# A change to a kernel

A Trainium2 kernel in Tile. Each change is traced through the code before it is run; then its result is given, and at the end why.

## The reference

~~~python
import math
import jax, jax.numpy as jnp
from jax import lax
import numpy as np
D_MODEL = 2048
BATCH = 1
SEQ = 512
DEPTH = 1
CHUNK = 64
GDN_HEAD_DIM = 128
GDN_WIDTH = D_MODEL // 2
GDN_HEADS = GDN_WIDTH // GDN_HEAD_DIM
SC_WIDTH = D_MODEL - GDN_WIDTH
GDN_CONV = 4
SC_CONV = 3
FFN_CONV = 3
N_MEM = 256
XATTN_HEADS = 4
XATTN_HEAD_DIM = D_MODEL // XATTN_HEADS
D_FF = ((8 * D_MODEL // 3 + 255) // 256) * 256
N_MIX_IN = 4 * GDN_WIDTH + 2 * GDN_HEADS + 3 * SC_WIDTH
EPS = 1e-6
kernel_name = 'hybrid_gdn_shortconv_memxattn_convffn'
def rmsnorm(x, w):
    xf = x.astype(jnp.float32)
    y = xf * lax.rsqrt(jnp.mean(xf * xf, axis=-1, keepdims=True) + EPS)
    return (y * w.astype(jnp.float32)).astype(x.dtype)
def l2norm(x):
    return x * lax.rsqrt(jnp.sum(x * x, axis=-1, keepdims=True) + EPS)
def causal_dwconv(x, w):
    K = w.shape[0]
    S = x.shape[1]
    w = w.astype(x.dtype)
    xp = jnp.pad(x, ((0, 0), (K - 1, 0), (0, 0)))
    y = xp[:, 0:S] * w[0]
    for j in range(1, K):
        y = y + xp[:, j:j + S] * w[j]
    return y
def gated_delta_rule(q, k, v, g, beta):
    Bsz, S, H, DK = q.shape
    DV = v.shape[-1]
    N = S // CHUNK
    def to_chunks(t):
        t = t.reshape((Bsz, N, CHUNK, H) + t.shape[3:])
        return jnp.moveaxis(t, 3, 1)
    q, k, v, g, beta = (to_chunks(t) for t in (q, k, v, g, beta))
    q = q * (DK ** -0.5)
    g = jnp.cumsum(g, axis=-1)
    causal = jnp.tril(jnp.ones((CHUNK, CHUNK), dtype=bool))
    strict = jnp.tril(jnp.ones((CHUNK, CHUNK), dtype=bool), k=-1)
    decay = jnp.exp(jnp.where(causal, g[..., :, None] - g[..., None, :], -jnp.inf))
    k_beta = k * beta[..., None]
    a_strict = jnp.where(strict, jnp.einsum('bhncd,bhnmd->bhncm', k_beta, k) * decay, 0.0)
    eye = jnp.eye(CHUNK, dtype=jnp.float32)
    rhs = jnp.concatenate([v * beta[..., None], k_beta * jnp.exp(g)[..., None]], axis=-1)
    sol = lax.linalg.triangular_solve(eye + a_strict, rhs, left_side=True, lower=True,
                                      unit_diagonal=True)
    u, w = sol[..., :DV], sol[..., DV:]
    attn = jnp.einsum('bhncd,bhnmd->bhncm', q, k) * decay
    q_dec = q * jnp.exp(g)[..., None]
    g_last = g[..., -1]
    k_dec = k * jnp.exp(g_last[..., None] - g)[..., None]
    def step(state, xs):
        q_i, k_i, u_i, w_i, attn_i, gl_i = xs
        v_new = u_i - jnp.einsum('bhcd,bhde->bhce', w_i, state)
        o_i = (jnp.einsum('bhcd,bhde->bhce', q_i, state)
               + jnp.einsum('bhcm,bhme->bhce', attn_i, v_new))
        state = (state * jnp.exp(gl_i)[..., None, None]
                 + jnp.einsum('bhcd,bhce->bhde', k_i, v_new))
        return state, o_i
    xs = tuple(jnp.moveaxis(t, 2, 0) for t in (q_dec, k_dec, u, w, attn, g_last))
    state0 = jnp.zeros((Bsz, H, DK, DV), jnp.float32)
    _, o = lax.scan(step, state0, xs)
    return jnp.transpose(o, (1, 0, 3, 2, 4)).reshape(Bsz, S, H, DV)
def gdn_group(proj, conv_w, a_log, dt_bias, out_gain):
    Bsz, S, _ = proj.shape
    W, H, Dh = GDN_WIDTH, GDN_HEADS, GDN_HEAD_DIM
    qkv = jax.nn.silu(causal_dwconv(proj[..., :3 * W], conv_w)).astype(jnp.float32)
    q = l2norm(qkv[..., :W].reshape(Bsz, S, H, Dh))
    k = l2norm(qkv[..., W:2 * W].reshape(Bsz, S, H, Dh))
    v = qkv[..., 2 * W:].reshape(Bsz, S, H, Dh)
    z = proj[..., 3 * W:4 * W].reshape(Bsz, S, H, Dh)
    b_raw = proj[..., 4 * W:4 * W + H].astype(jnp.float32)
    a_raw = proj[..., 4 * W + H:4 * W + 2 * H].astype(jnp.float32)
    beta = jax.nn.sigmoid(b_raw)
    g = -jnp.exp(a_log.astype(jnp.float32)) * jax.nn.softplus(a_raw + dt_bias.astype(jnp.float32))
    o = gated_delta_rule(q, k, v, g, beta)
    o = rmsnorm(o, out_gain).astype(proj.dtype) * jax.nn.silu(z)
    return o.reshape(Bsz, S, W)
def shortconv_group(proj, conv_w):
    off = 4 * GDN_WIDTH + 2 * GDN_HEADS
    b_gate = proj[..., off:off + SC_WIDTH]
    c_gate = proj[..., off + SC_WIDTH:off + 2 * SC_WIDTH]
    h = proj[..., off + 2 * SC_WIDTH:off + 3 * SC_WIDTH]
    return b_gate * causal_dwconv(c_gate * h, conv_w)
def memory_xattn(h, mem_n, w_q, w_k, w_v, w_o):
    Bsz, S, _ = h.shape
    q = (h @ w_q).reshape(Bsz, S, XATTN_HEADS, XATTN_HEAD_DIM)
    k = (mem_n @ w_k).reshape(Bsz, N_MEM, XATTN_HEADS, XATTN_HEAD_DIM)
    v = (mem_n @ w_v).reshape(Bsz, N_MEM, XATTN_HEADS, XATTN_HEAD_DIM)
    s = jnp.einsum('bshd,bmhd->bhsm', q, k).astype(jnp.float32) * (XATTN_HEAD_DIM ** -0.5)
    p = jax.nn.softmax(s, axis=-1).astype(v.dtype)
    o = jnp.einsum('bhsm,bmhd->bshd', p, v).reshape(Bsz, S, D_MODEL)
    return o @ w_o
def conv_ffn(h, w_up, conv_w, w_down):
    u = causal_dwconv(h @ w_up, conv_w)
    gate, up = u[..., :D_FF], u[..., D_FF:]
    return (jax.nn.silu(gate) * up) @ w_down
def setup_inputs(seed: int = 0) -> dict:
    key = jax.random.key(seed)
    ks = jax.random.split(key, 24)
    L, D = DEPTH, D_MODEL
    out_scale = (3 * DEPTH) ** -0.5
    def normal(k, shape, std):
        return jax.random.normal(k, shape, jnp.float32) * std
    def gain(k, shape):
        return 1.0 + normal(k, shape, 0.02)
    dt = jnp.exp(jax.random.uniform(ks[6], (L, GDN_HEADS), jnp.float32,
                                    math.log(1e-3), math.log(1e-1)))
    return {
        'x': normal(ks[0], (BATCH, SEQ, D), 1.0),
        'mem': normal(ks[1], (BATCH, N_MEM, D), 1.0),
        'mix_norm': gain(ks[2], (L, D)),
        'w_mix_in': normal(ks[3], (L, D, N_MIX_IN), D ** -0.5),
        'gdn_conv': normal(ks[4], (L, GDN_CONV, 3 * GDN_WIDTH), GDN_CONV ** -0.5),
        'gdn_a_log': jnp.log(jax.random.uniform(ks[5], (L, GDN_HEADS), jnp.float32, 1.0, 16.0)),
        'gdn_dt_bias': dt + jnp.log(-jnp.expm1(-dt)),
        'gdn_out_norm': gain(ks[7], (L, GDN_HEAD_DIM)),
        'sc_conv': normal(ks[8], (L, SC_CONV, SC_WIDTH), SC_CONV ** -0.5),
        'w_mix_out': normal(ks[9], (L, D, D), D ** -0.5 * out_scale),
        'xattn_norm': gain(ks[10], (L, D)),
        'mem_norm': gain(ks[11], (L, D)),
        'w_xq': normal(ks[12], (L, D, D), D ** -0.5),
        'w_xk': normal(ks[13], (L, D, D), D ** -0.5),
        'w_xv': normal(ks[14], (L, D, D), D ** -0.5),
        'w_xo': normal(ks[15], (L, D, D), D ** -0.5 * out_scale),
        'ffn_norm': gain(ks[16], (L, D)),
        'w_ffn_up': normal(ks[17], (L, D, 2 * D_FF), D ** -0.5),
        'ffn_conv': normal(ks[18], (L, FFN_CONV, 2 * D_FF), FFN_CONV ** -0.5),
        'w_ffn_down': normal(ks[19], (L, D_FF, D), D_FF ** -0.5 * out_scale),
        'final_norm': gain(ks[20], (D,)),
    }
def reference(x, mem, mix_norm, w_mix_in, gdn_conv, gdn_a_log, gdn_dt_bias, gdn_out_norm,
              sc_conv, w_mix_out, xattn_norm, mem_norm, w_xq, w_xk, w_xv, w_xo,
              ffn_norm, w_ffn_up, ffn_conv, w_ffn_down, final_norm):
    for l in range(DEPTH):
        h = rmsnorm(x, mix_norm[l])
        proj = h @ w_mix_in[l]
        y_gdn = gdn_group(proj, gdn_conv[l], gdn_a_log[l], gdn_dt_bias[l], gdn_out_norm[l])
        y_sc = shortconv_group(proj, sc_conv[l])
        x = x + jnp.concatenate([y_gdn, y_sc], axis=-1) @ w_mix_out[l]
        h = rmsnorm(x, xattn_norm[l])
        mem_n = rmsnorm(mem, mem_norm[l])
        x = x + memory_xattn(h, mem_n, w_xq[l], w_xk[l], w_xv[l], w_xo[l])
        h = rmsnorm(x, ffn_norm[l])
        x = x + conv_ffn(h, w_ffn_up[l], ffn_conv[l], w_ffn_down[l])
    return rmsnorm(x, final_norm)
_drawn_inputs = setup_inputs
def setup_inputs(seed=0):
    import zlib
    import numpy as np
    out = dict(_drawn_inputs(seed))
    spreads = {}
    factors = {'mix_norm': 3.627,
     'gdn_out_norm': 24.706,
     'xattn_norm': 8.0,
     'mem_norm': 8.0,
     'ffn_norm': 21.286,
     'final_norm': 8.252}
    for name, (base, spread) in spreads.items():
        noise = np.random.default_rng([zlib.crc32(name.encode()), seed]).standard_normal(out[name].shape)
        drawn = base * np.exp(spread * noise) if base else spread * noise
        out[name] = __import__('jax').numpy.asarray(drawn.astype(out[name].dtype))
    for name, factor in factors.items():
        out[name] = (out[name] * factor).astype(out[name].dtype)
    return out
~~~

## The kernel

This version passes the check below.

~~~python
from contextlib import ExitStack
import numpy as np
import concourse.bass as bass
import concourse.tile as tile
from concourse import mybir
from concourse._compat import with_exitstack
F32 = mybir.dt.float32
F32R = mybir.dt.float32r
AF = mybir.ActivationFunctionType
ALU = mybir.AluOpType
AX = mybir.AxisListType
P = 128
S = 512
D = 2048
KT = D // P
H = 8
NMEM = 256
XH = 4
XD = D // XH
DFF = 5632
NF = DFF // P
FC = 4
EPS = 1e-6
NEG = -1.0e30
B = 32
NB = P // B
G = 8
CB = B // G
C_MIXN, C_XN, C_MEMN, C_FFNN, C_FINN = 0, 16, 32, 48, 64
C_GCONV = 80
C_SCONV = C_GCONV + 24 * 4
C_FCONV = C_SCONV + 8 * 3
C_GAIN = C_FCONV + 88 * 3
C_ALOG = C_GAIN + 1
C_DTB = C_ALOG + 8
NCOL = C_DTB + 8
M_ID, M_U, M_ADDU, M_STRU, M_BLK = range(5)
NMASK = 5
def masks():
    r = np.arange(P)
    row, col = r[:, None], r[None, :]
    out = np.zeros((P, NMASK, P), np.float32)
    out[:, M_ID] = row == col
    out[:, M_U] = row <= col
    out[:, M_ADDU] = np.where(row <= col, 0.0, NEG)
    out[:, M_STRU] = row < col
    out[:, M_BLK] = row // B == col // B
    return out
def identities():
    out = np.zeros((4 * NB, G, CB, B), np.float32)
    for c in range(B):
        out[:, c // CB, c % CB, c] = 1.0
    return out.reshape(P, CB, B)
@with_exitstack
def trunk(ctx: ExitStack, tc: tile.TileContext, g):
    nc = tc.nc
    cpool = ctx.enter_context(tc.tile_pool(name="cpool", bufs=1))
    tp = ctx.enter_context(tc.tile_pool(name="tp", bufs=66))
    wp = ctx.enter_context(tc.tile_pool(name="wp", bufs=4))
    sp = ctx.enter_context(tc.tile_pool(name="sp", bufs=2))
    psm = ctx.enter_context(tc.tile_pool(name="psm", bufs=3, space=bass.MemoryType.PSUM))
    psg = ctx.enter_context(tc.tile_pool(name="psg", bufs=5, space=bass.MemoryType.PSUM))
    dpool = ctx.enter_context(tc.tile_pool(name="dpool", bufs=1, space=bass.MemoryType.DRAM))
    wk_d = dpool.tile([KT, P, XH * NMEM], F32, tag="wk_d", name="wk_d")
    mo_d = dpool.tile([2 * XH, P, D], F32, tag="mo_d", name="mo_d")
    x1_d = dpool.tile([KT, P, S], F32, tag="x1_d", name="x1_d")
    nd_d = [dpool.tile([4, NB, B, B], F32, tag=f"nd_d{i}", name=f"nd_d{i}") for i in range(2)]
    xd_d = [dpool.tile([4, NB, B, B], F32, tag=f"xd_d{i}", name=f"xd_d{i}") for i in range(2)]
    y_d = dpool.tile([H, P, S], F32, tag="y_d", name="y_d")
    gc_d = dpool.tile([4, H, P], F32, tag="gc_d", name="gc_d")
    uid = [0]
    def nm(s):
        uid[0] += 1
        return f"{s}_{uid[0]}"
    def T(s, dt=F32):
        return tp.tile([P, S], dt, tag="t", name=nm(s))
    def PM(s="pm"):
        return psm.tile([P, S], F32, tag="pm", name=nm(s))
    def PG(s="pg"):
        return psg.tile([P, S], F32, tag="pg", name=nm(s))
    def v4(ap):
        return ap.rearrange("p (j c) -> p j c", j=4)
    def f(ap):
        return ap.bitcast(F32)
    def bc(ap, n):
        return ap.unsqueeze(2).broadcast_to([P, ap.shape[1], n])
    cols = cpool.tile([P, NCOL], F32, tag="cols", name="cols")
    nc.sync.dma_start(cols, g["cols"])
    mk = cpool.tile([P, NMASK, P], F32, tag="mk", name="mk")
    ones = cpool.tile([P, P], F32, tag="ones", name="ones")
    nc.vector.memset(ones, 1.0)
    onesr = cpool.tile([P, P], F32R, tag="onesr", name="onesr")
    nc.vector.tensor_copy(onesr, ones)
    def col(c, n=1):
        return cols[:, c : c + n]
    def mrep(i):
        return mk[:, i : i + 1, :].broadcast_to([P, 4, P])
    cst = cpool.tile([P, 4], F32, tag="cst", name="cst")
    nc.vector.memset(cst[:, 0:1], EPS)
    nc.scalar.copy(cst[:, 2:3], cst[:, 0:1])
    nc.vector.memset(cst[:, 1:2], 128.0 * EPS * 4.0 * EPS)
    hgain = cpool.tile([P, 1], F32, tag="hgain", name="hgain")
    nc.vector.tensor_scalar(hgain, col(C_GAIN), 0.5, None, op0=ALU.mult)
    def wpiece(src):
        st = wp.tile([P, 1024], F32, tag="wst", name=nm("wst"), bufs=3)
        shape = list(src.shape)
        stv = st
        if len(shape) == 3:
            stv = st.rearrange("p (a b) -> p a b", a=shape[1])
        nc.sync.dma_start(stv, src)
        hi = wp.tile([P, 1024], F32R, tag="whi", name=nm("whi"))
        lo = wp.tile([P, 1024], F32R, tag="wlo", name=nm("wlo"))
        nc.scalar.copy(hi, st)
        nc.vector.tensor_tensor(lo, st, f(hi), op=ALU.subtract)
        return hi, lo
    def split(t, s):
        th, tl = T(s + "h", F32R), T(s + "l", F32R)
        nc.scalar.copy(th, t)
        nc.vector.tensor_tensor(tl, t, f(th), op=ALU.subtract)
        return th, tl
    def mm3(ps, wh, wl, xh, xl, first, last):
        nc.tensor.matmul(ps, wh, xh, start=first, stop=False)
        nc.tensor.matmul(ps, wh, xl, start=False, stop=False)
        nc.tensor.matmul(ps, wl, xh, start=False, stop=last)
    def proj(src, xs, ps, kt=KT, per=8, ready=None):
        for i in range(kt // per):
            hi, lo = ready[i] if ready else wpiece(src(i))
            for k in range(per):
                kk = i * per + k
                xh, xl = xs[kk]
                mm3(ps, hi[:, k * P : (k + 1) * P], lo[:, k * P : (k + 1) * P], xh, xl, kk == 0, kk == kt - 1)
    clock = [0.0]
    chains = []
    def weave(chain, wait):
        chains.append([chain, clock[0] + wait])
    def tick(cost):
        clock[0] += cost
        for c in list(chains):
            if c[1] <= clock[0]:
                held = next(c[0], None)
                if held is None:
                    chains.remove(c)
                else:
                    clock[0] += held[0]
                    c[1] = clock[0] + held[1]
    tiles = []
    for h in range(H):
        tiles += [4 * h + t for t in range(4)]
    for i in range(8):
        tiles += [32 + t * 8 + i for t in (1, 2, 0)]
    order = [(t, i) for t in tiles for i in range(2)]
    ahead = []
    def wproj(ps, xs):
        for i in range(2):
            while order and len(ahead) < 2:
                ahead.append(wpiece(g["w_mix"][order.pop(0)]))
            hi, lo = ahead.pop(0)
            for k in range(8):
                kk = i * 8 + k
                mm3(ps, hi[:, k * P : (k + 1) * P], lo[:, k * P : (k + 1) * P], *xs[kk], kk == 0, kk == KT - 1)
                tick(0.65)
    def rsqrt(ms, ps, scale, bias):
        n = ms.shape[1]
        def tmp(s2):
            if n >= 256:
                return T(s2)[:, :n]
            return sp.tile([P, n], F32, tag=f"rs{n}{s2}", name=nm(s2))
        y = tmp("rsy")
        nc.scalar.activation(y, ps, AF.Ln, scale=scale, bias=bias)
        nc.scalar.activation(y, y, AF.Exp, scale=-0.5)
        t = tmp("rst")
        nc.vector.tensor_tensor(t, y, y, op=ALU.mult)
        nc.vector.scalar_tensor_tensor(t, t, -0.5, ms, op0=ALU.mult, op1=ALU.mult)
        nc.vector.scalar_tensor_tensor(y, t, 1.5, y, op0=ALU.add, op1=ALU.mult)
        return y
    def rstd(ps, ms):
        nc.vector.tensor_scalar(ms, ps, 1.0 / D, EPS, op0=ALU.mult, op1=ALU.add)
        return rsqrt(ms, ps, 1.0 / D, cst[:, 0:1])
    def rstd_rows(accs):
        n = accs[0].shape[1]
        ps = PM("psn")[:, :n]
        for i, acc in enumerate(accs):
            nc.tensor.matmul(ps, ones, acc, start=i == 0, stop=i == len(accs) - 1)
        return rstd(ps, T("ms")[:, :n])
    def add_squares(acc, x, first):
        if first:
            nc.scalar.activation(acc, x, AF.Square)
        else:
            sq = T("sq")[:, : x.shape[1]]
            nc.scalar.activation(sq, x, AF.Square)
            nc.gpsimd.tensor_tensor(acc, acc, sq, op=ALU.add)
    macc = cpool.tile([P, S], F32, tag="macc", name="macc")
    mws, m2s = [], []
    early = {}
    for i in range(KT // 2):
        m2 = T("mem")
        nc.scalar.dma_start(m2.rearrange("p (k m) -> p k m", k=2), g["mem"][2 * i : 2 * i + 2].rearrange("k p m -> p k m"))
        m2s.append(m2)
    with tc.manual_schedule(engines={mybir.EngineType.Activation, mybir.EngineType.DVE, mybir.EngineType.SP}):
        for i in range(KT // 2):
            if i in (0, 2):
                early[0, i // 2] = wpiece(g["w_xk"][0, i // 2])
            mh, ml = T("mwh", F32R), T("mwl", F32R)
            for k in range(2):
                sl = slice(k * NMEM, (k + 1) * NMEM)
                c = col(C_MEMN + 2 * i + k)
                nc.scalar.activation(mh[:, sl], m2s[i][:, sl], AF.Identity, scale=c)
                nc.vector.scalar_tensor_tensor(ml[:, sl], m2s[i][:, sl], c, f(mh)[:, sl], op0=ALU.mult, op1=ALU.subtract)
                mws.append((mh[:, sl], ml[:, sl]))
    rmem = cpool.tile([P, 2, NMEM], F32, tag="rmem", name="rmem")
    def mem_norm():
        for i in range(KT // 2):
            add_squares(macc, m2s[i], i == 0)
        rmem_t = rstd_rows([macc[:, :NMEM], macc[:, NMEM:]])
        for k in range(2):
            nc.vector.tensor_copy(rmem[:, k, :], rmem_t)
    def mem_proj(w, then=None):
        out = []
        for n2 in range(KT // 2):
            ps = PM("psk")
            for q in range(2):
                first = [early[0, i] for i in range(2)] if then and n2 == 0 and q == 0 else None
                proj(lambda i: w[2 * n2 + q, i], mws, ps[:, q * NMEM : (q + 1) * NMEM], ready=first)
            if then and n2 == 0:
                then()
            t = T("kt")
            nc.vector.tensor_tensor(t.rearrange("p (q m) -> p q m", q=2), ps.rearrange("p (q m) -> p q m", q=2), rmem, op=ALU.mult)
            th, tl = T("kth", F32R), T("ktl", F32R)
            nc.scalar.copy(th, t)
            nc.vector.tensor_tensor(tl, t, f(th), op=ALU.subtract)
            for q in range(2):
                out.append((th[:, q * NMEM : (q + 1) * NMEM], tl[:, q * NMEM : (q + 1) * NMEM]))
        return out
    kts = mem_proj(g["w_xk"], mem_norm)
    nc.sync.dma_start(mk, g["masks"])
    ident = mk[:, M_ID, :]
    idb = cpool.tile([P, CB, B], F32, tag="idb", name="idb")
    nc.sync.dma_start(idb, g["idb"])
    xacc = cpool.tile([P, S], F32, tag="xacc", name="xacc")
    xts = []
    for i in range(KT):
        xt = T("x0")
        nc.gpsimd.dma_start(xt, g["x"][i])
        add_squares(xacc, xt, i == 0)
        xts.append(xt)
        wkt = [T("wka"), T("wkb")]
        for q in range(2):
            hi, lo = wpiece(g["w_xq"][i, q])
            ps = PG("pswk")
            for hh in range(2):
                for k in range(4):
                    kk = (2 * q + hh) * 4 + k
                    kl = hh * 4 + k
                    mm3(ps[:, hh * NMEM : (hh + 1) * NMEM], hi[:, kl * P : (kl + 1) * P], lo[:, kl * P : (kl + 1) * P], kts[kk][0], kts[kk][1], k == 0, k == 3)
            nc.scalar.activation(wkt[q], ps, AF.Identity, scale=col(C_XN + i))
            nc.scalar.dma_start(wk_d[i][:, q * S : (q + 1) * S], wkt[q])
    vts = mem_proj(g["w_xv"])
    NG = 2 * H
    wba = T("wba")[:, : KT * NG].rearrange("p (k n) -> p k n", k=KT)
    nc.sync.dma_start(wba, g["w_ba"])
    wb = T("wbs", F32R).rearrange("p (k n) -> p k n", k=KT)
    nc.scalar.copy(wb[:, :, 0:NG], wba)
    nc.vector.tensor_tensor(wb[:, :, NG:], wba, f(wb[:, :, 0:NG]), op=ALU.subtract)
    r0 = rstd_rows([xacc])
    hs = []
    for hd in range(XH):
        for ng in range(4):
            while len(hs) < min(KT, (hd * 4 + ng + 1) * KT // 13 + 1):
                i = len(hs)
                nc.vector.scalar_tensor_tensor(xts[i], xts[i], col(C_MIXN + i), r0, op0=ALU.mult, op1=ALU.mult)
                hs.append(split(xts[i], "h"))
            pss = [PG("psmo") for _ in range(2)]
            for q in range(2):
                hi, lo = wpiece(g["w_xo"][hd, ng, q])
                for mt in range(2):
                    for k in range(2):
                        kk = q * 2 + k
                        vh, vl = vts[hd * 4 + kk]
                        msl = slice(mt * P, (mt + 1) * P)
                        wsl = slice(k * S, (k + 1) * S)
                        nc.tensor.matmul(pss[mt], vh[:, msl], hi[:, wsl], start=kk == 0, stop=False)
                        nc.tensor.matmul(pss[mt], vh[:, msl], lo[:, wsl], start=False, stop=False)
                        nc.tensor.matmul(pss[mt], vl[:, msl], hi[:, wsl], start=False, stop=kk == 3)
            for mt in range(2):
                mt_t = T("mo")
                nc.scalar.copy(mt_t, pss[mt])
                nc.scalar.dma_start(mo_d[2 * hd + mt][:, ng * S : (ng + 1) * S], mt_t)
    def C32(s):
        return cpool.tile([P, 4, H], F32, tag=s, name=s)
    def rep4(ap):
        return ap.unsqueeze(1).broadcast_to([P, 4, H])
    beta, gr, tmp1 = C32("beta"), C32("gr"), C32("tmp1")
    gc, gl, kd, egl = C32("gc"), C32("gl"), C32("kd"), C32("egl")
    def gates(ps):
        rows = T("rows")[: 4 * H]
        nc.scalar.copy(rows, ps[: 4 * H])
        yield 0, 1.5
        pst = PG("psbt")
        for j in range(4):
            nc.tensor.transpose(pst[:, j * 4 * H : (j + 1) * 4 * H], rows[:, j * P : (j + 1) * P], ident[: 4 * H, : 4 * H])
        bat2 = cpool.tile([P, 4, 4 * H], F32, tag="bat2", name="bat2")
        nc.vector.tensor_copy(bat2, pst[:, : 16 * H].rearrange("p (j n) -> p j n", j=4))
        bat = cpool.tile([P, 4, 2 * H], F32, tag="bat", name="bat")
        nc.vector.tensor_tensor(bat, bat2[:, :, : 2 * H], bat2[:, :, 2 * H :], op=ALU.add)
        nc.scalar.activation(beta, bat[:, :, 0:8], AF.Exp, scale=-1.0)
        nc.vector.tensor_scalar(beta, beta, 1.0, None, op0=ALU.add)
        nc.vector.reciprocal(beta, beta)
        nc.vector.tensor_tensor(gr, bat[:, :, 8:16], rep4(col(C_DTB, 8)), op=ALU.add)
        nc.vector.scalar_tensor_tensor(tmp1, gr, -1.0, gr, op0=ALU.mult, op1=ALU.max)
        nc.scalar.activation(tmp1, tmp1, AF.Exp, scale=-1.0)
        nc.scalar.activation(tmp1, tmp1, AF.Ln, bias=1.0)
        nc.vector.scalar_tensor_tensor(gr, gr, 0.0, tmp1, op0=ALU.max, op1=ALU.add)
        na = cpool.tile([P, H], F32, tag="na", name="na")
        nc.scalar.activation(na, col(C_ALOG, 8), AF.Exp)
        nc.vector.scalar_tensor_tensor(gr, gr, -1.0, rep4(na), op0=ALU.mult, op1=ALU.mult)
        yield 0.9, 8.0
        psc = PG("psgc")
        gr2 = gr.rearrange("p j h -> p (j h)")
        nc.tensor.matmul(psc[:, 0:32], mk[:, M_U, :], gr2, start=True, stop=True)
        nc.tensor.matmul(psc[:, 32:64], ones, gr2, start=True, stop=True)
        nc.vector.tensor_copy(gc.rearrange("p j h -> p (j h)"), psc[:, 0:32])
        nc.vector.tensor_copy(gl.rearrange("p j h -> p (j h)"), psc[:, 32:64])
        nc.vector.tensor_tensor(kd, gl, gc, op=ALU.subtract)
        nc.scalar.activation(kd, kd, AF.Exp)
        nc.scalar.activation(egl, gl, AF.Exp)
        yield 0.9, 1.5
        psg_t = PG("psgt")
        nc.tensor.transpose(psg_t[0:32, 0:P], gc.rearrange("p j h -> p (j h)"), ident)
        gct = cpool.tile([32, P], F32, tag="gct", name="gct")
        nc.scalar.copy(gct, psg_t[0:32, 0:P])
        nc.gpsimd.dma_start(gc_d.rearrange("j h c -> (j h) c"), gct)
        yield 0.2, 0
    psba = PM("psba")
    for k in range(KT):
        nc.tensor.matmul(psba[: 2 * NG], wb[:, k], hs[k][0], start=k == 0, stop=False)
        nc.tensor.matmul(psba[:NG], wb[:, k, 0:NG], hs[k][1], start=False, stop=k == KT - 1)
    weave(gates(psba), 0)
    def conv(ps, acc, c, taps):
        nc.scalar.activation(acc, ps, AF.Identity, scale=col(c + taps - 1))
        for i in range(1, taps):
            nc.vector.scalar_tensor_tensor(acc[:, i:], ps[:, : S - i], col(c + taps - 1 - i), acc[:, i:], op0=ALU.mult, op1=ALU.add)
    ys = [None] * KT
    def qkvz(h):
        out = []
        for t in range(3):
            ps = PM("psq")
            wproj(ps, hs)
            acc = T("cv")
            conv(ps, acc, C_GCONV + (t * 8 + h) * 4, 4)
            th = T("th")
            nc.scalar.activation(th, acc, AF.Tanh, scale=0.5)
            nc.vector.scalar_tensor_tensor(acc, th, 1.0, acc, op0=ALU.add, op1=ALU.mult)
            out.append(acc)
        z = T("z")
        weave(delta(h, *out, z), 6.0)
        ps = PM("psz")
        wproj(ps, hs)
        nc.scalar.activation(z, ps, AF.Tanh, scale=0.5)
        nc.vector.scalar_tensor_tensor(z, z, 1.0, ps, op0=ALU.add, op1=ALU.mult)
    def four(ps, lhs, rhs):
        for j in range(4):
            nc.tensor.matmul(v4(ps)[:, j], lhs(j), rhs(j), start=True, stop=True)
    def delta(h, q, k, v, z):
        q4, k4, v4_ = v4(q), v4(k), v4(v)
        gb = T("gb")
        nc.gpsimd.dma_start(v4(gb), gc_d[:, h, :].unsqueeze(0).broadcast_to([P, 4, P]))
        dt = T("dt")
        for j in range(4):
            nc.vector.scalar_tensor_tensor(v4(dt)[:, j], v4(gb)[:, j], gc[:, j, h : h + 1], mk[:, M_ADDU, :], op0=ALU.subtract, op1=ALU.add)
        nc.scalar.activation(dt, dt, AF.Exp)
        qd, ke = T("qd"), gb
        nc.scalar.activation(ke, gb, AF.Exp)
        nc.gpsimd.tensor_tensor(qd, ke, q, op=ALU.mult)
        nc.gpsimd.tensor_tensor(ke, ke, k, op=ALU.mult)
        dts = T("dts")
        nc.gpsimd.tensor_tensor(v4(dts), v4(dt), mrep(M_STRU), op=ALU.mult)
        pst = PG("pskt")
        for j in range(4):
            nc.tensor.transpose(v4(pst)[:, j], k4[:, j], ident)
        psk = PG("pskk")
        four(psk, lambda j: k4[:, j], lambda j: k4[:, j])
        yield 1.4, 1.0
        ss = sp.tile([P, 4], F32, tag="ss", name=nm("ss"))
        junk = T("junk")
        for j in range(4):
            nc.scalar.activation(v4(junk)[:, j], v4(pst)[:, j], AF.Square, accum_out=ss[:, j : j + 1])
        nc.vector.tensor_scalar(ss, ss, 4.0 * EPS, None, op0=ALU.add)
        bk = sp.tile([P, 4], F32, tag="bk", name=nm("bk"))
        nc.vector.reciprocal(bk, ss)
        nc.vector.tensor_tensor(bk, bk, beta[:, :, h], op=ALU.mult)
        nk = sp.tile([P, 4], F32, tag="nk", name=nm("nk"))
        nc.scalar.activation(nk, ss, AF.Ln, scale=0.25)
        nc.scalar.activation(nk, nk, AF.Exp, scale=0.5)
        kx = T("kx")
        nc.vector.tensor_tensor(v4(kx), v4(pst), bc(kd[:, :, h], P), op=ALU.mult)
        nt = T("nt")
        for j in range(4):
            nc.vector.scalar_tensor_tensor(v4(nt)[:, j], v4(psk)[:, j], bk[:, j : j + 1], v4(dts)[:, j], op0=ALU.mult, op1=ALU.mult)
        psq = PG("pskq")
        four(psq, lambda j: k4[:, j], lambda j: q4[:, j])
        psv = PG("psvt")
        for j in range(4):
            nc.tensor.transpose(v4(psv)[:, j], v4_[:, j], ident)
        nc.vector.tensor_tensor(dt, psq, dt, op=ALU.mult)
        at = dt
        nc.vector.tensor_tensor(v4(v), v4(psv), bc(nk, P), op=ALU.mult)
        yield 1.4, 2.5
        nd = T("nd")
        nc.vector.tensor_tensor(v4(nd), v4(nt), mrep(M_BLK), op=ALU.mult)
        ndc = T("ndc")[:, : 4 * B].rearrange("p (j c) -> p j c", j=4)
        nc.vector.tensor_reduce(ndc, v4(nd).rearrange("p j (b c) -> p j c b", c=B), axis=AX.X, op=ALU.add)
        nc.sync.dma_start(nd_d[h % 2].rearrange("j b r c -> (b r) j c"), ndc)
        ab = []
        for i in range(2):
            t = T("ab")
            src = nd_d[h % 2][:, :, i * B // 2 : (i + 1) * B // 2, :].rearrange("j b r c -> (j b) (r c)")
            nc.sync.dma_start(t, src.unsqueeze(1).broadcast_to([4 * NB, G, B * B // 2]))
            ab.append(t.rearrange("p (r c) -> p r c", c=B))
        x = T("xb")[:, : CB * B].rearrange("p (c r) -> p c r", c=CB)
        nc.gpsimd.tensor_copy(x, idb)
        tm = T("tm")
        yield 0, 12.0
        for m in range(B - 1):
            r = B - 1 - m
            t = tm[:, : r * CB].rearrange("p (c i) -> p c i", c=CB)
            am = ab[m // (B // 2)][:, m % (B // 2), m + 1 :].unsqueeze(1).broadcast_to([P, CB, r])
            nc.vector.tensor_tensor(t, am, x[:, :, m : m + 1].broadcast_to([P, CB, r]), op=ALU.mult)
            nc.vector.tensor_tensor(x[:, :, m + 1 :], x[:, :, m + 1 :], t, op=ALU.subtract)
            if m % 3 == 2:
                yield 0, 2.5
        nc.sync.dma_start(xd_d[h % 2].rearrange("j b (g c) r -> (j b g) c r", g=G), x)
        xd = T("xd")[:, : 4 * B].rearrange("p (j r) -> p j r", j=4)
        nc.sync.dma_start(xd, xd_d[h % 2].rearrange("j b c r -> (b c) j r"))
        pt = T("pt")
        blk = mk[:, M_BLK, :].rearrange("p (b c) -> p b c", c=B).unsqueeze(1).broadcast_to([P, 4, NB, B])
        nc.vector.tensor_tensor(v4(pt).rearrange("p j (b c) -> p j b c", c=B), xd.unsqueeze(2).broadcast_to([P, 4, NB, B]), blk, op=ALU.mult)
        yield 0, 12.5
        psa = PG("psa")
        for j in range(4):
            nc.tensor.transpose(v4(psa)[:, j], v4(pt)[:, j], ident)
        bt = T("bt")
        nc.scalar.copy(bt, psa)
        yield 0.5, 4.5
        for s in (32, 64):
            pairs = [(slice(2 * i * s, (2 * i + 1) * s), slice((2 * i + 1) * s, (2 * i + 2) * s)) for i in range(P // (2 * s))]
            ps1 = PG("ps1")
            ww = T("ww")
            for ev, od in pairs:
                for j in range(4):
                    nc.tensor.matmul(v4(ps1)[od, j, ev], v4(nt)[ev, j, od], v4(bt)[ev, j, ev], start=True, stop=True)
                nc.scalar.copy(v4(ww)[od, :, ev], v4(ps1)[od, :, ev])
            yield 0.5, 2.8
            ps2 = PG("ps2")
            for ev, od in pairs:
                for j in range(4):
                    nc.tensor.matmul(v4(ps2)[ev, j, od], v4(ww)[od, j, ev], v4(pt)[od, j, od], start=True, stop=True)
            if s == 32:
                ev, od = pairs[0]
                for j in range(4):
                    nc.tensor.matmul(v4(ps2)[od, j, ev], v4(pt)[od, j, od], v4(ww)[od, j, ev], start=True, stop=True)
                nc.vector.tensor_tensor(v4(bt)[od, :, ev], v4(bt)[od, :, ev], v4(ps2)[od, :, ev], op=ALU.subtract)
            for ev, od in pairs:
                nc.vector.tensor_tensor(v4(pt)[ev, :, od], v4(pt)[ev, :, od], v4(ps2)[ev, :, od], op=ALU.subtract)
            yield 0.7, 2.8
        pso = PG("pso")
        st = None
        for j in range(4):
            r = v4(v)[:, j]
            if j:
                pr = PG("pr")
                nc.tensor.matmul(pr[:, :P], v4(ke)[:, j], st, start=True, stop=True)
                nc.vector.tensor_tensor(r, r, pr[:, :P], op=ALU.subtract)
                yield 0.3, 1.0
            pv = PG("pv")
            nc.tensor.matmul(pv[:, :P], v4(pt)[:, j], r, start=True, stop=True)
            vn = sp.tile([P, P], F32, tag="vn", name=nm("vn"))
            nc.scalar.activation(vn, pv[:, :P], AF.Identity, scale=bk[:, j : j + 1])
            yield 0.3, 1.2
            if j:
                nc.tensor.matmul(v4(pso)[:, j], st, v4(qd)[:, j], start=True, stop=False)
            nc.tensor.matmul(v4(pso)[:, j], vn, v4(at)[:, j], start=j == 0, stop=True)
            if j < 3:
                pss = PG("pss")
                nc.tensor.matmul(pss[:, :P], v4(kx)[:, j], vn, start=True, stop=True)
                sn = sp.tile([P, P], F32, tag="st", name=nm("st"))
                if j:
                    nc.vector.scalar_tensor_tensor(sn, st, egl[:, j, h : h + 1], pss[:, :P], op0=ALU.mult, op1=ALU.add)
                else:
                    nc.vector.tensor_copy(sn, pss[:, :P])
                st = sn
            yield 0.6, 1.2
        s1 = T("s1")
        nc.scalar.activation(q, q, AF.Square, scale=0.128)
        nc.scalar.activation(s1, pso, AF.Square)
        nc.gpsimd.tensor_tensor(s1, s1, q, op=ALU.add)
        sh, sl = split(s1, "sn")
        yield 0, 6.0
        psn = PG("psn")
        nc.tensor.matmul(psn, onesr, sh, start=True, stop=False)
        nc.tensor.matmul(psn, onesr, sl, start=False, stop=True)
        nc.scalar.activation(s1, psn, AF.Ln, bias=cst[:, 1:2], scale=1.0 / P)
        nc.scalar.activation(s1, s1, AF.Exp, scale=-0.5)
        y = T("y")
        nc.vector.scalar_tensor_tensor(y, pso, hgain, s1, op0=ALU.mult, op1=ALU.mult)
        nc.gpsimd.tensor_tensor(y, y, z, op=ALU.mult)
        nc.sync.dma_start(y_d[h], y)
        yield 0.5, 0
    for h in range(H):
        qkvz(h)
    for i in range(8):
        for t in (1, 2, 0):
            ps = PM("pssc")
            wproj(ps, hs)
            if t == 1:
                cg = T("cg")
                nc.scalar.copy(cg, ps)
            elif t == 2:
                nc.vector.tensor_tensor(cg, ps, cg, op=ALU.mult)
                y = T("ysc")
                c = C_SCONV + 3 * i
                nc.scalar.activation(y, cg, AF.Identity, scale=col(c + 2))
                for a in (1, 2):
                    nc.vector.scalar_tensor_tensor(y[:, a:], cg[:, : S - a], col(c + 2 - a), y[:, a:], op0=ALU.mult, op1=ALU.add)
            else:
                nc.vector.tensor_tensor(y, ps, y, op=ALU.mult)
        ys[8 + i] = y
    while chains:
        tick(1.0)
    for h in range(H):
        ys[h] = T("yg")
        nc.sync.dma_start(ys[h], y_d[h])
    yp = [split(y, "yp") for y in ys]
    acc1 = cpool.tile([P, S], F32, tag="macc", name="acc1")
    x1p = []
    for n in range(KT):
        ps = PM("psx1")
        proj(lambda i: g["w_mo"][n, i], yp, ps)
        x0 = T("x0r")
        nc.sync.dma_start(x0, g["x"][n])
        nc.vector.tensor_tensor(x0, ps, x0, op=ALU.add)
        nc.sync.dma_start(x1_d[n], x0)
        add_squares(acc1, x0, n == 0)
        x1p.append(split(x0, "x1"))
    rs1 = cpool.tile([P, 4], F32, tag="rs1", name="rs1")
    nrs = cpool.tile([P, 4], F32, tag="nrs", name="nrs")
    def att_norm():
        psr = PG("psr")
        for j in range(4):
            nc.tensor.matmul(psr[:, j : j + 1], acc1[:, j * P : (j + 1) * P], ones[:, 0:1], start=True, stop=True)
        ms4 = cpool.tile([P, 4], F32, tag="ms4", name="ms4")
        nc.vector.tensor_scalar(rs1, rstd(psr[:, 0:4], ms4), XD**-0.5, None, op0=ALU.mult)
        nc.vector.tensor_scalar(nrs, rs1, -1.0, None, op0=ALU.mult)
    pth = [T("pth", F32R) for _ in range(8)]
    ptl = [T("ptl", F32R) for _ in range(8)]
    probs = []
    def turn():
        while probs:
            j, gq, pr = probs.pop(0)
            pt4 = PG("ppt")
            for a in range(4):
                nc.tensor.transpose(v4(pt4)[:, a], v4(pr)[:, a], ident)
            for a in range(4):
                dst = slice(j * P, (j + 1) * P)
                nc.scalar.copy(pth[4 * gq + a][:, dst], v4(pt4)[:, a])
                nc.vector.tensor_tensor(ptl[4 * gq + a][:, dst], v4(pt4)[:, a], f(pth[4 * gq + a])[:, dst], op=ALU.subtract)
    for half in range(2):
        for gq in range(2):
            pss = [(PG if gq else PM)("pss") for _ in range(2)]
            for kp in range(KT // 2):
                hi, lo = wpiece(wk_d[2 * kp : 2 * kp + 2, :, gq * S : (gq + 1) * S].rearrange("k p m -> p k m"))
                for tq in range(2):
                    tsl = slice((2 * half + tq) * P, (2 * half + tq + 1) * P)
                    for k in range(2):
                        kk = 2 * kp + k
                        xh, xl = x1p[kk]
                        wsl = slice(k * S, (k + 1) * S)
                        nc.tensor.matmul(pss[tq], xh[:, tsl], hi[:, wsl], start=kk == 0, stop=False)
                        nc.tensor.matmul(pss[tq], xh[:, tsl], lo[:, wsl], start=False, stop=False)
                        nc.tensor.matmul(pss[tq], xl[:, tsl], hi[:, wsl], start=False, stop=kk == KT - 1)
            turn()
            if half == 0 and gq == 0:
                att_norm()
            for tq in range(2):
                j = 2 * half + tq
                s3 = pss[tq].rearrange("p (h m) -> p h m", h=2)
                mx = sp.tile([P, 2], F32, tag="mx", name=nm("mx"))
                nc.vector.tensor_reduce(mx, s3, axis=AX.X, op=ALU.max)
                nc.vector.tensor_scalar(mx, mx, nrs[:, j : j + 1], None, op0=ALU.mult)
                pr = T("pr")
                p3 = pr.rearrange("p (h m) -> p h m", h=2)
                sm = sp.tile([P, 2], F32, tag="sm", name=nm("sm"))
                for hh in range(2):
                    nc.scalar.activation(p3[:, hh], s3[:, hh], AF.Exp, bias=mx[:, hh : hh + 1], scale=rs1[:, j : j + 1], accum_out=sm[:, hh : hh + 1])
                nc.vector.reciprocal(sm, sm)
                nc.vector.tensor_tensor(p3, p3, bc(sm, NMEM), op=ALU.mult)
                probs.append((j, gq, pr))
    pp = list(zip(pth, ptl))
    acc2 = cpool.tile([P, S], F32, tag="xacc", name="acc2")
    x2, x2p = [], []
    x2s = []
    def out_proj(n, part):
        if part == 0:
            x2s.append((PM("psx2"), *wpiece(mo_d[:, :, n * P : (n + 1) * P].rearrange("k p n -> p k n"))))
        ps, hi, lo = x2s[n]
        for k in range(4 * part, 4 * part + 4):
            mm3(ps, hi[:, k * P : (k + 1) * P], lo[:, k * P : (k + 1) * P], *pp[k], k == 0, k == 7)
    for n in range(2):
        out_proj(n, 0)
    turn()
    for n in range(KT):
        if n >= 2:
            out_proj(n, 0)
        out_proj(n, 1)
        ps = x2s[n][0]
        x1 = T("x2")
        nc.sync.dma_start(x1, x1_d[n])
        nc.vector.tensor_tensor(x1, ps, x1, op=ALU.add)
        add_squares(acc2, x1, n == 0)
        th, tl = T("x2h", F32R), T("x2l", F32R)
        c = col(C_FFNN + n)
        nc.scalar.activation(th, x1, AF.Identity, scale=c)
        nc.vector.scalar_tensor_tensor(tl, x1, c, f(th), op0=ALU.mult, op1=ALU.subtract)
        x2.append(x1)
        x2p.append((th, tl))
    r2 = []
    acc3 = cpool.tile([P, S], F32, tag="macc", name="acc3")
    def ffn_up(c):
        out = []
        for i in range(FC * c, FC * c + FC):
            us = []
            for t in (i, NF + i):
                ps = PM("psu")
                proj(lambda i2: g["w_up"][t, i2], x2p, ps)
                if not r2:
                    r2.append(rstd_rows([acc2]))
                u = T("u")
                nc.vector.tensor_tensor(u, ps, r2[0], op=ALU.mult)
                cv = T("ucv")
                cc = C_FCONV + 3 * t
                nc.scalar.activation(cv, u, AF.Identity, scale=col(cc + 2))
                for a in (1, 2):
                    nc.vector.scalar_tensor_tensor(cv[:, a:], u[:, : S - a], col(cc + 2 - a), cv[:, a:], op0=ALU.mult, op1=ALU.add)
                us.append(cv)
            nc.scalar.activation(us[0], us[0], AF.Silu)
            nc.vector.tensor_tensor(us[0], us[0], us[1], op=ALU.mult)
            out.append(split(us[0], "hd"))
        return out
    def ffn_down(c, hid):
        for n2 in range(KT // 2):
            hi, lo = wpiece(g["w_dn"][c, n2])
            for q in range(2):
                n = 2 * n2 + q
                ps = PG("psd")
                for k in range(FC):
                    o = k * 2 * P + q * P
                    mm3(ps, hi[:, o : o + P], lo[:, o : o + P], hid[k][0], hid[k][1], k == 0, k == FC - 1)
                nc.vector.tensor_tensor(x2[n], ps, x2[n], op=ALU.add)
    def ffn_down_last(c, hid):
        S2 = S // 2
        for half in range(2):
            ts = slice(half * S2, (half + 1) * S2)
            for n2 in range(KT // 2):
                hi, lo = wpiece(g["w_dn"][c, n2])
                for q in range(2):
                    n = 2 * n2 + q
                    ps = PG("psd")[:, :S2]
                    for k in range(FC):
                        o = k * 2 * P + q * P
                        mm3(ps, hi[:, o : o + P], lo[:, o : o + P], hid[k][0][:, ts], hid[k][1][:, ts], k == 0, k == FC - 1)
                    xn = x2[n][:, ts]
                    nc.vector.tensor_tensor(xn, ps, xn, op=ALU.add)
                    if n == KT - 1:
                        last = T("sq")[:, :S2]
                        nc.scalar.activation(last, xn, AF.Square)
                    else:
                        add_squares(acc3[:, ts], xn, n == 0)
            r3 = rstd_rows([acc3[:, ts], last])
            if half == 0:
                nc.scalar.activation(cst[:, 3:4], r3[:, 0:1], AF.Ln)
            for n in range(KT):
                if n % 2 == 0:
                    o2 = T("o")
                o = o2[:, (n % 2) * S2 : (n % 2 + 1) * S2]
                xn = x2[n][:, ts]
                c2 = col(C_FINN + n)
                if n in (1, 4, 7, 9, 12, 14):
                    nc.scalar.activation(xn, xn, AF.Identity, scale=c2)
                    nc.gpsimd.tensor_tensor(o, xn, r3, op=ALU.mult)
                else:
                    nc.vector.scalar_tensor_tensor(o, xn, c2, r3, op0=ALU.mult, op1=ALU.mult)
                if n % 2:
                    nc.sync.dma_start(g["out"][n - 1 : n + 1, :, ts].rearrange("k p s -> p k s"), o2.rearrange("p (k s) -> p k s", k=2))
    prev = None
    for c in range(NF // FC):
        hid = ffn_up(c)
        if prev is not None:
            ffn_down(c - 1, prev)
        prev = hid
    ffn_down_last(NF // FC - 1, prev)
def kernel(**inputs):
    import concourse.bacc as bacc
    from concourse.bass_utils import run_bass_kernel_spmd
    a = {k: np.asarray(v) for k, v in inputs.items()}
    W = 1024
    def tiles(w):
        n = w.shape[1] // P
        return np.ascontiguousarray(w.reshape(2, 8, P, n, P).transpose(3, 0, 2, 1, 4)).reshape(n, 2, P, 1024)
    wm = a["w_mix_in"][0]
    order = []
    for h in range(H):
        for t in range(4):
            order.append(wm[:, t * W + h * P : t * W + (h + 1) * P])
    order.append(wm[:, 4 * W + 2 * H :])
    w_mix = tiles(np.concatenate(order, axis=1))
    def vec(v):
        return v.reshape(-1, P).T
    def taps(w):
        return w.reshape(w.shape[0], -1, P).transpose(2, 1, 0).reshape(P, -1)
    cols = np.concatenate(
        [vec(a["mix_norm"][0]), vec(a["xattn_norm"][0]), vec(a["mem_norm"][0]), vec(a["ffn_norm"][0]), vec(a["final_norm"]),
         taps(a["gdn_conv"][0]), taps(a["sc_conv"][0]), taps(a["ffn_conv"][0]), vec(a["gdn_out_norm"][0]),
         np.broadcast_to(a["gdn_a_log"][0], (P, H)), np.broadcast_to(a["gdn_dt_bias"][0], (P, H))], axis=1)
    arrays = {
        "x": np.ascontiguousarray(a["x"][0].T).reshape(KT, P, S),
        "mem": np.ascontiguousarray(a["mem"][0].T).reshape(KT, P, NMEM),
        "cols": np.ascontiguousarray(cols),
        "masks": masks(),
        "idb": identities(),
        "w_mix": w_mix,
        "w_ba": np.ascontiguousarray(wm[:, 4 * W : 4 * W + 2 * H].reshape(KT, P, 2 * H).transpose(1, 0, 2)),
        "w_mo": tiles(a["w_mix_out"][0]),
        "w_xk": tiles(a["w_xk"][0]),
        "w_xv": tiles(a["w_xv"][0]),
        "w_xq": np.ascontiguousarray(a["w_xq"][0].reshape(KT, P, 2, 8, P).transpose(0, 2, 4, 3, 1)).reshape(KT, 2, P, 1024),
        "w_xo": np.ascontiguousarray(a["w_xo"][0].reshape(XH, 2, 2, P, 4, S).transpose(0, 4, 1, 3, 2, 5)).reshape(XH, 4, 2, P, 1024),
        "w_up": tiles(a["w_ffn_up"][0]),
        "w_dn": np.ascontiguousarray(a["w_ffn_down"][0].reshape(NF // FC, FC, P, KT // 2, 2 * P).transpose(0, 3, 2, 1, 4)).reshape(NF // FC, KT // 2, P, 1024),
    }
    nc = bacc.Bacc("TRN2", target_bir_lowering=False, num_devices=1)
    g = {n: nc.dram_tensor(f"in_{n}", v.shape, F32, kind="ExternalInput").ap() for n, v in arrays.items()}
    g["out"] = nc.dram_tensor("out_x", (KT, P, S), F32, kind="ExternalOutput").ap()
    with tile.TileContext(nc) as tc:
        trunk(tc, g)
    r = run_bass_kernel_spmd(nc, [{f"in_{n}": v for n, v in arrays.items()}], core_ids=[0])
    out = r.results[0]["out_x"]
    return np.ascontiguousarray(out.reshape(D, S).T).reshape(1, S, D)
~~~

## The check

Each version is built for the chip and then run in the instruction-level simulator with its race detector on. The run must end, and the outputs must be finite and agree with the reference within bounds. A version can fail by a data race, a semaphore race, a deadlock, NaN or inf, wrong values, a read of memory that it has not written, or a refusal by the build. The simulator fills memory that was never written with NaN and refuses most reads of bytes that still belong to an earlier tile. Tile gives a tile its slot at its first write; tiles of one tag take their slots in the order in which the code first writes them, while other ready work may be reordered; a deadlock over slots is found when the kernel is built. The race detector takes semaphore waits and drains, with what follows from them, as order. Queue order serves between TensorE's matmuls and transposes, except in the row-tile case below; on another engine it does not order a compute instruction's write after an earlier compute instruction's read, whatever the distance. It also counts as data races, when nothing orders them, two engines on one PSUM bank and 32-partition quadrant, reads included; two matmuls from different row tiles of one tiling mode into one bank and quadrant; and two Pool instructions in which different Q7 cores both read or both write the same 16 partitions, the cores being counted from each operand's start partition. A wait on an engine's compute instruction covers its earlier compute instructions. Most reads of SBUF or PSUM bytes last written under another tensor's name are refused, padding included.

## Change 1, to the kernel above

~~~diff
--- before.py
+++ after.py
@@ -351,8 +351,11 @@
             nc.scalar.activation(th, acc, AF.Tanh, scale=0.5)
             nc.vector.scalar_tensor_tensor(acc, th, 1.0, acc, op0=ALU.add, op1=ALU.mult)
             out.append(acc)
+            if t == 0:
+                gb = T("gb")
+                nc.gpsimd.dma_start(v4(gb), gc_d[:, h, :].unsqueeze(0).broadcast_to([P, 4, P]))
         z = T("z")
-        weave(delta(h, *out, z), 6.0)
+        weave(delta(h, *out, z, gb), 6.0)
         ps = PM("psz")
         wproj(ps, hs)
         nc.scalar.activation(z, ps, AF.Tanh, scale=0.5)
@@ -360,10 +363,8 @@
     def four(ps, lhs, rhs):
         for j in range(4):
             nc.tensor.matmul(v4(ps)[:, j], lhs(j), rhs(j), start=True, stop=True)
-    def delta(h, q, k, v, z):
+    def delta(h, q, k, v, z, gb):
         q4, k4, v4_ = v4(q), v4(k), v4(v)
-        gb = T("gb")
-        nc.gpsimd.dma_start(v4(gb), gc_d[:, h, :].unsqueeze(0).broadcast_to([P, 4, P]))
         dt = T("dt")
         for j in range(4):
             nc.vector.scalar_tensor_tensor(v4(dt)[:, j], v4(gb)[:, j], gc[:, j, h : h + 1], mk[:, M_ADDU, :], op0=ALU.subtract, op1=ALU.add)
@@ -498,7 +499,8 @@
         psn = PG("psn")
         nc.tensor.matmul(psn, onesr, sh, start=True, stop=False)
         nc.tensor.matmul(psn, onesr, sl, start=False, stop=True)
-        nc.scalar.activation(s1, psn, AF.Ln, bias=cst[:, 1:2], scale=1.0 / P)
+        nc.vector.tensor_scalar(s1, psn, 1.0 / P, 128.0 * EPS * 4.0 * EPS, op0=ALU.mult, op1=ALU.add)
+        nc.scalar.activation(s1, s1, AF.Ln)
         nc.scalar.activation(s1, s1, AF.Exp, scale=-0.5)
         y = T("y")
         nc.vector.scalar_tensor_tensor(y, pso, hgain, s1, op0=ALU.mult, op1=ALU.mult)
~~~

### Trace

1. The diff, hunk by hunk.
 - `qkvz`: after the `t == 0` projection, a `gb = T("gb")` tile (pool `tp`, tag `t`, 66 slots) is filled by a GpSimd-queue DMA from `gc_d[:, h, :]`, and `gb` is passed to `delta`.
 - `delta`: it takes `gb` as a parameter; its own allocation and DMA are gone.
 - Norm tail: the Ln activation on `psn` with `scale`/`bias` becomes a VectorE `tensor_scalar` from `psn` into `s1`, followed by an in-place Ln on `s1`.

2. Who writes `gc_d`? The only writer is in the last working segment of `gates`: `nc.gpsimd.dma_start(gc_d.rearrange("j h c -> (j h) c"), gct)`. `gates` is a Python generator, started by `weave(gates(psba), 0)` and advanced only by `tick`. Its instructions are therefore traced when `tick` calls `next`. The question is whether that call comes before the moved read in `qkvz(0)`.

3. Clock by hand. `clock[0]` starts at 0.0, and nothing ticks before the first `wproj`; `proj` has no tick. The gates chain has wake time 0. `wproj` ticks 0.65 for each k, 2 × 8 = 16 times.
 - Tick 1: clock 0.65 ≥ 0. Segment one runs (the `rows` copy) and yields `0, 1.5`. Clock 0.65, wake 2.15.
 - Ticks 2 and 3: 1.30 and 1.95, both below 2.15.
 - Tick 4: 2.60 ≥ 2.15. Segment two runs (transposes, beta, `gr`) and yields `0.9, 8.0`. Clock 3.50, wake 11.50.
 - Ticks 5 to 16: twelve more, 3.50 + 7.80 = 11.30. That is below 11.50, so nothing runs.
 The first projection ends with `gates` suspended at its second yield. `gc` itself has not been computed.

4. What follows in `qkvz(0)` at t = 0: `conv`, Tanh, the `scalar_tensor_tensor`, `out.append(acc)`, then the new `nc.gpsimd.dma_start(v4(gb), gc_d[:, h, :]...)`. None of these tick. So the read of `gc_d[:, 0, :]` is traced while the writer does not yet exist in the program.

5. When does the write come? In the t = 1 projection: tick 1 gives 11.95 ≥ 11.50, segment three runs (`gc`, `gl`, `kd`, `egl`) and yields `0.9, 1.5`: clock 12.85, wake 14.35. Two ticks reach 14.15, the third 14.80, and segment four then issues the `gc_d` write. That is four ticks into t = 1, one whole stage after the read.

6. Could dependency tracking restore the order? Dependencies come from the access history in traced order. A read traced before the write makes the write wait for the read (a write-after-read edge), never the read for the write. `gc_d` is a DRAM tile with `bufs=1` and its own tag, and no earlier line writes it. The head-0 read therefore meets bytes nobody has written, on every schedule.

7. Did the old placement escape this? There `delta(0)` first ran at least 6.0 after the third projection, well past 14.80, so the write came first. For h = 1 onward the moved read also follows the write; only head 0 is hit.

8. Were the NaNs to travel on: `gb` enters `dt` through `op0=ALU.subtract`, then Exp, `qd` and `ke`, and so all of head 0. That is a consequence of the same read.

9. Slots: `gb` is now first written before the t = 1 tiles. The standing tiles are 32 `hs` halves; a delta names roughly twenty more, and the next head adds about five with the early `gb`. That stays below 66, and the allocation order still follows traced order, so no slot cycle shows.

10. Norm tail. The `tensor_scalar` has one PSUM input and an fp32 SBUF output, legal on VectorE. It computes `psn`/128 + 128·EPS·4·EPS, with the same constant the bias column held. Is `s1` free to overwrite? `split` read it earlier, and `sh` and `sl` feed the matmuls that `psn` depends on; Tile tracks the accesses besides. The following Ln reads `s1` after VectorE's write, a tracked cross-engine dependency. This hunk closes as equivalent.

11. Weighing: the norm tail and the slots raise nothing. The moved DMA for head 0 is certain on every schedule: 11.30 against a wake time of 11.50 leaves `gc_d` unwritten. The forecast is a failure on a read of never-written memory, with NaN in head 0 only as a later symptom should the read itself be let through.

Verdict before the run: it reads memory that it has not written, or goes out of bounds (chance of passing: 3 in 100).

### Result

The version produced NaN or inf.

~~~text
NonfiniteError: gc_d_83 has 65536 nan elements, 100%
~~~

## Trying a fix

Steps 3 to 6 found it: head 0's moved read of `gc_d` precedes its write in traced order. `gc_d_83` is that tile; the 65536 elements, 100%, are the broadcast source `[P, 4, P]`, 128·4·128. The read must follow the write, which step 5 places inside the t = 1 projection.

~~~diff
--- before.py
+++ after.py
@@ -352,5 +352,5 @@
             nc.vector.scalar_tensor_tensor(acc, th, 1.0, acc, op0=ALU.add, op1=ALU.mult)
             out.append(acc)
-            if t == 0:
+            if t == 1:
                 gb = T("gb")
                 nc.gpsimd.dma_start(v4(gb), gc_d[:, h, :].unsqueeze(0).broadcast_to([P, 4, P]))
~~~

Segment four of `gates` runs at the fourth tick of head 0's t = 1 projection, at clock 14.80, so the write of `gc_d` is traced before the DMA, and Tile makes the DMA wait for it. The DMA is still ahead of the t = 2 projection. `gb` holds its slot of the 66 for a shorter time than in the failed version. The remaining risk is a slot cycle or a fault in the norm tail; both look unlikely. Chance of passing: 92 in 100.

The patched version passed the check.

The run confirms that the `gb` DMA after the t = 1 projection reads a written `gc_d`; the slots and the VectorE norm tail passed with it, though no run tested either hunk alone and the patched version was not run on a chip. The patch cures the fault. It gives up one projection of lead on every head, where only head 0 needed it: `t == (1 if h == 0 else 0)`, which was not run, would keep the lead of the other heads.

## Why change 1 failed

Tile takes dependencies from the access history in traced order: a read traced before the write never waits for it. Before the change the same DMA stood in `delta`, which `weave(..., 6.0)` started only after head 0's third projection.

A chip would be harmed (not run): the order is fixed in the program, so head 0 would use whatever HBM held for its decay.

The trace in hindsight. The forecast named the real cause. Step 3 decided it, with step 4; the clock values of steps 3 and 5 hold. Step 5's "one whole stage after the read" is false: by its own count the write is traced four ticks after the read, a quarter of a projection.

Step 11 put NaN "only as a later symptom"; the message reports it on `gc_d` itself, at the source of the read.

Step 9 rested on an estimate: "roughly twenty more" is 22 with `gb`, and the q, k, v and z of the head in `delta` were left out. It also counted one delta, though a delta's yields add up to more clock than one head's ticks, so two deltas overlap. The patched version builds and runs with `gb` allocated after the t = 1 projection, which settles the slots for that placement. The failed version got past the build too, where a deadlock over slots would have been found.

Step 10 called the norm hunk equivalent. The patched version keeps the VectorE form and passed, which agrees with it.

To carry over. When a read of a tile is moved earlier in code whose producer is a generator advanced by a tick clock, compute the clock at the first trip and check that the write has already been traced there.
